# A change to a kernel

A Trainium2 kernel in Tile. Each change is traced through the code before it is run; then its result is given, and at the end why.

## The inputs

From the reference program:

~~~python
D_MODEL = 1024
BATCH = 1
SEQ = 1024
DEPTH = 1
CHUNK = 64
EPS = 1e-6
GLA_HEADS = 4
GLA_DK = 128
GLA_DV = 128
GLA_LOWRANK = 16
GLA_TAU = 16.0
GLA_QK = GLA_HEADS * GLA_DK
GLA_V = GLA_HEADS * GLA_DV
SGU_GROUPS = 4
SGU_GROUP_DIM = 128
SGU_BLOCK = 128
SGU_W = SGU_GROUPS * SGU_GROUP_DIM
PEER_HEADS = 8
PEER_DKEY = 256
PEER_NKEYS = 128
PEER_TOPK = 16
PEER_EXPERTS = PEER_NKEYS * PEER_NKEYS
PEER_TOKEN_BLOCK = 128
IN_COLS = (GLA_QK, GLA_QK, GLA_V, GLA_V, GLA_LOWRANK, SGU_W, SGU_W, D_MODEL, D_MODEL)
IN_WIDTH = sum(IN_COLS)
kernel_name = "hybrid_gla_sgu_peer_block"
_drawn_inputs = setup_inputs
def setup_inputs(seed: int = 0) -> dict:
    key = jax.random.key(seed)
    ks = jax.random.split(key, 24)
    f32 = jnp.float32
    L, D = DEPTH, D_MODEL
    nrm = lambda k, shape, scale: jax.random.normal(k, shape, f32) * scale
    return {
        "x": jax.random.normal(ks[0], (BATCH, SEQ, D), f32),
        "norm1_g": 1.0 + nrm(ks[1], (L, D), 0.02),
        "w_in": nrm(ks[2], (L, D, IN_WIDTH), D ** -0.5),
        "w_gate_up": nrm(ks[3], (L, GLA_LOWRANK, GLA_QK), GLA_LOWRANK ** -0.5),
        "b_gate": 1.0 + nrm(ks[4], (L, GLA_QK), 0.1),
        "gla_norm_g": 1.0 + nrm(ks[5], (L, GLA_V), 0.02),
        "sgu_ln_g": 1.0 + nrm(ks[6], (L, SGU_W), 0.02),
        "sgu_ln_b": nrm(ks[7], (L, SGU_W), 0.02),
        "sgu_w": nrm(ks[8], (L, SGU_GROUPS, SGU_BLOCK, SGU_BLOCK), 0.5 * SGU_BLOCK ** -0.5),
        "sgu_b": 1.0 + nrm(ks[9], (L, SGU_GROUPS, SGU_BLOCK), 0.02),
        "w_branch_a": nrm(ks[10], (L, GLA_V, D), GLA_V ** -0.5),
        "w_branch_b": nrm(ks[11], (L, SGU_W, D), SGU_W ** -0.5),
        "w_out": nrm(ks[12], (L, D, D), D ** -0.5),
        "norm2_g": 1.0 + nrm(ks[13], (L, D), 0.02),
        "peer_wq": nrm(ks[14], (L, D, PEER_HEADS * PEER_DKEY), D ** -0.5),
        "peer_k1": nrm(ks[15], (L, PEER_NKEYS, PEER_DKEY // 2), (PEER_DKEY // 2) ** -0.5),
        "peer_k2": nrm(ks[16], (L, PEER_NKEYS, PEER_DKEY // 2), (PEER_DKEY // 2) ** -0.5),
        "peer_u": nrm(ks[17], (L, PEER_EXPERTS, D), D ** -0.5),
        "peer_v": nrm(ks[18], (L, PEER_EXPERTS, D), PEER_HEADS ** -0.5),
        "final_g": 1.0 + nrm(ks[19], (D,), 0.02),
    }
def setup_inputs(seed=0):
    import zlib
    import numpy as np
    out = dict(_drawn_inputs(seed))
    spreads = {}
    factors = {'gla_norm_g': 64.664,
     'sgu_ln_g': 140.776,
     'sgu_ln_b': 138.804,
     'sgu_b': 65.345,
     'final_g': 22.737,
     'norm2_g': 20.09}
    for name, (base, spread) in spreads.items():
        noise = np.random.default_rng([zlib.crc32(name.encode()), seed]).standard_normal(out[name].shape)
        drawn = base * np.exp(spread * noise) if base else spread * noise
        out[name] = __import__('jax').numpy.asarray(drawn.astype(out[name].dtype))
    for name, factor in factors.items():
        out[name] = (out[name] * factor).astype(out[name].dtype)
    return out
~~~

## The kernel

This version passes the check below. Parts that the changes do not touch are left out, as marked.

~~~python
from contextlib import ExitStack
import concourse.bass as bass
import concourse.tile as tile
from concourse import mybir
from concourse.masks import make_identity
from concourse._compat import with_exitstack
F32 = mybir.dt.float32
F32R = mybir.dt.float32r
BF16 = mybir.dt.bfloat16
I32 = mybir.dt.int32
U32 = mybir.dt.uint32
AF = mybir.ActivationFunctionType
ALU = mybir.AluOpType
AX = mybir.AxisListType
PSUM = bass.MemoryType.PSUM
DRAM = bass.MemoryType.DRAM
P = 128
T = 1024
D = 1024
DC = D // P
NBLK = T // P
EPS = 1e-6
HEADS = 8
TOPK = 16
HK = HEADS * TOPK
NEG = -3.0e38
GROUPS = (3, 3, 2)
NGATHER = 1
GI = 3
TS = 64
TC = 16
RECTS = ((0, 1, 16), (1, 1, 8), (2, 2, 5), (4, 4, 3), (8, 8, 1))
NCAND = sum(na * nb for _, na, nb in RECTS)
CH_SV, CH_K, CH_V, CH_R, CH_SU, CH_Q, CH_GA, CH_GB = 0, 4, 8, 12, 16, 20, 24, 32
@with_exitstack
def block_kernel(ctx: ExitStack, tc: tile.TileContext, a, out):
    nc = tc.nc
    NA = sum(GROUPS[:NGATHER])
    NB = NBLK - NA
    TB = NB * P
    const = ctx.enter_context(tc.tile_pool(name="const", bufs=1))
    keep = ctx.enter_context(tc.tile_pool(name="keep", bufs=1))
    gat = ctx.enter_context(tc.tile_pool(name="gat", bufs=1))
    dram = ctx.enter_context(tc.tile_pool(name="dram", bufs=1, space=DRAM))
    pmm = ctx.enter_context(tc.tile_pool(name="pmm", bufs=4, space=PSUM))
    psm = ctx.enter_context(tc.tile_pool(name="psm", bufs=2, space=PSUM))
    pgv = ctx.enter_context(tc.tile_pool(name="pgv", bufs=1, space=PSUM))
    tkx = ctx.enter_context(ExitStack())
    tk = tkx.enter_context(tc.tile_pool(name="tk", bufs=2))
    ident = const.tile([P, P], F32, name="ident")
    make_identity(nc, ident)
    eps_t = const.tile([P, 1], F32, name="eps_t")
    nc.vector.memset(eps_t, EPS)
    iota_f = const.tile([P, P], F32, name="iota_f")
    nc.gpsimd.iota(iota_f, pattern=[[1, P]], base=0, channel_multiplier=0,
                   allow_small_or_imprecise_dtypes=True)
    h_d = [dram.tile([P, D], F32, name=f"h_d{b}") for b in range(NBLK)]
    n2_d = [dram.tile([P, D], F32, name=f"n2_d{b}") for b in range(NBLK)]
    s_d = [dram.tile([P, 2 * HEADS, P], F32, name=f"s_d{b}") for b in range(NBLK)]
    idx_f = [keep.tile([P, HK], F32, name=f"idx_f{b}") for b in range(NBLK)]
    gate = [keep.tile([P, HK], F32, name=f"gate{b}") for b in range(NBLK)]
    state0 = keep.tile([P, 4, P], F32, name="state", tag="state", bufs=2)
    nc.vector.memset(state0, 0.0)
    S = {"state": state0}
    def mm_ps(name):
        t = pmm.tile([P, 512], F32, name=name, tag="mm")
        return t
    def sm_ps(name):
        t = psm.tile([P, 512], F32, name=name, tag="sm")
        return t
    def rstd_of(pool, ss, scale, n, name):
        v = pool.tile([P, n], F32, name=name + "v", tag=name + "v", bufs=2)
        nc.vector.tensor_scalar(v, ss, scale, EPS, op0=ALU.mult, op1=ALU.add)
        s = pool.tile([P, n], F32, name=name + "s", tag=name + "s", bufs=2)
        nc.scalar.activation(s, v, AF.Sqrt)
        r = pool.tile([P, n], F32, name=name + "r", tag=name + "r", bufs=2)
        nc.vector.reciprocal(r, s)
        q = pool.tile([P, n], F32, name=name + "q", tag=name + "q", bufs=2)
# ... lines 79 to 83 left out
    def rms_rows(pool, x, g, o, name):
        ss = pool.tile([P, 1], F32, name=name + "ss", tag=name + "ss", bufs=2)
        nc.scalar.activation(o, x, AF.Square, accum_out=ss)
        r = rstd_of(pool, ss, 1.0 / D, 1, name)
        nc.vector.scalar_tensor_tensor(o, x, r, g, op0=ALU.mult, op1=ALU.mult)
    def transpose_split(src, hi, lo, nch):
        for c0 in range(0, nch, 4):
            ps = sm_ps("tp")
            for c in range(4):
                nc.tensor.transpose(ps[:, c * P:(c + 1) * P], src[:, (c0 + c) * P:(c0 + c + 1) * P], ident)
            pv = ps.rearrange("p (c t) -> p c t", c=4)
            nc.scalar.activation(hi[:, c0:c0 + 4, :], pv, AF.Copy)
            nc.vector.tensor_tensor(lo[:, c0:c0 + 4, :], pv, hi[:, c0:c0 + 4, :].bitcast(F32), op=ALU.subtract)
    def bcast_row(pool, src, n, name, tag=None):
        t = pool.tile([P, n], F32, name=name, tag=tag or name)
        nc.sync.dma_start(t, src.to_broadcast([P, n]))
        return t
    kT = const.tile([P, 2, P], F32, name="kT")
    nc.sync.dma_start(kT, a["kT"])
    def front(g0, nb, pump):
        TG = nb * P
        with ExitStack() as fx:
            fp = fx.enter_context(tc.tile_pool(name=f"fp{g0}", bufs=1))
            wp = fx.enter_context(tc.tile_pool(name=f"wp{g0}", bufs=2))
            wk = fx.enter_context(tc.tile_pool(name=f"wk{g0}", bufs=2))
            def load_w(src, c0, n):
                hi = wp.tile([P, DC, n * P], F32R, name="whi", tag="whi")
                lo = wp.tile([P, DC, n * P], F32R, name="wlo", tag="wlo")
                for j in range(n):
                    raw = wp.tile([P, DC, P], F32, name="wraw", tag="wraw", bufs=2)
                    nc.sync.dma_start(raw, src[c0 + j])
                    sl = slice(j * P, (j + 1) * P)
                    nc.scalar.activation(hi[:, :, sl], raw, AF.Copy)
                    nc.vector.tensor_tensor(lo[:, :, sl], raw, hi[:, :, sl].bitcast(F32), op=ALU.subtract)
                return hi, lo
            def mm3(ps, lh, ll, rh, rl, n, first=True, last=True):
                for c in range(n):
                    nc.tensor.matmul(ps, lh(c), rh(c), start=first and c == 0, stop=False)
                    nc.tensor.matmul(ps, lh(c), rl(c), start=False, stop=False)
                    nc.tensor.matmul(ps, ll(c), rh(c), start=False, stop=last and c == n - 1)
            g1 = bcast_row(fp, a["g1"], D, "g1", tag="grow")
            wga = fp.tile([17, 512], F32, name="wga")
            nc.sync.dma_start(wga, a["w_ga"])
            mask = fp.tile([P, P], F32, name="mask")
            dif = fp.tile([P, P], F32, name="dif")
# ... lines 129 to 132 left out
            ind = fp.tile([P, 2], F32, name="ind")
# ... lines 134 to 136 left out
            nh = fp.tile([P, DC, TG], F32R, name="nh", tag="nh")
            nl = fp.tile([P, DC, TG], F32R, name="nl", tag="nl")
            for b in range(nb):
                xr = wk.tile([P, D], F32, name="xr", tag="row", bufs=3)
                nc.sync.dma_start(xr, a["x"][(g0 + b) * P:(g0 + b + 1) * P, :])
                n1 = wk.tile([P, D], F32, name="n1", tag="row", bufs=3)
# ... lines 143 to 145 left out
            def proj_nat(c0, evac):
                for half in range(2):
                    hi, lo = load_w(a["wt"], c0 + 2 * half, 2)
                    for b in range(nb):
                        bl = slice(b * P, (b + 1) * P)
                        ps = mm_ps("pn")
                        mm3(ps[:, :256], lambda c: nh[:, c, bl], lambda c: nl[:, c, bl],
                            lambda c: hi[:, c, :], lambda c: lo[:, c, :], DC)
                        evac(b, half, ps[:, :256])
            def proj_tr(src, c0, n, evac, mh=None, ml=None):
                mh, ml = (nh, nl) if mh is None else (mh, ml)
                for c2 in range(0, n, 2):
                    hi, lo = load_w(src, c0 + c2, 2)
                    for j in range(2):
                        sl = slice(j * P, (j + 1) * P)
                        ps = mm_ps("pt")
                        mm3(ps[:, :TG], lambda c: hi[:, c, sl], lambda c: lo[:, c, sl],
                            lambda c: mh[:, c, :], lambda c: ml[:, c, :], DC)
                        evac(c2 + j, ps[:, :TG])
            ybh = fp.tile([P, 4, TG], F32R, name="ybh", tag="ya")
            ybl = fp.tile([P, 4, TG], F32R, name="ybl", tag="yb")
            yah = fp.tile([P, 4, TG], F32R, name="yah", tag="yc")
            yal = fp.tile([P, 4, TG], F32R, name="yal", tag="yd")
            with tc.tile_pool(name=f"sg{g0}", bufs=1) as sg:
                bs = sg.tile([1, 512], F32, name="bs")
                nc.sync.dma_start(bs, a["sgu_b"])
                wsp = sg.tile([P, 4, P], F32, name="wsp")
                nc.sync.dma_start(wsp, a["sgu_wT"])
                nc.vector.memset(wsp[64:128, :, 0:64], 0.0)
                ones1 = sg.tile([1, P], F32, name="ones1")
# ... lines 176 to 178 left out
                sv = [sg.tile([P, 512], F32, name=f"sv{b}") for b in range(nb)]
                proj_nat(CH_SV, lambda b, half, ps: nc.scalar.activation(
                    sv[b][:, half * 256:(half + 1) * 256], ps, AF.Gelu_apprx_tanh))
                su = sg.tile([P, 4, TG], F32, name="su")
                proj_tr(a["wt"], CH_SU, 4, lambda c, ps: nc.scalar.activation(
                    su[:, c, :], ps, AF.Gelu_apprx_tanh))
                for b in range(nb):
                    st = wk.tile([P, 6], F32, name="st", tag="st")
                    nc.vector.bn_stats(st, sv[b])
                    mv = wk.tile([P, 2], F32, name="mv", tag="mv")
                    nc.vector.bn_aggr(mv, st)
                    r = rstd_of(wk, mv[:, 1:2], 1.0, 1, "rv")
                    vn = wk.tile([P, 512], F32, name="vn", tag="w5", bufs=3)
# ... lines 192 to 200 left out
                    yb = wk.tile([P, 4, P], F32, name="yb", tag="w5", bufs=3)
# ... lines 202 to 205 left out
            with tc.tile_pool(name=f"gl{g0}", bufs=1) as gl:
                gout = bcast_row(gl, a["gla_g"], 512, "gout")
                nc.vector.tensor_scalar(gout, gout, 0.5, None, op0=ALU.mult)
                alr = gl.tile([17, TG], F32, name="alr")
                nc.vector.memset(alr, 1.0)
                wal = gl.tile([P, DC, 16], F32, name="wal")
                nc.sync.dma_start(wal, a["walr"])
                wah = wp.tile([P, DC, P], F32R, name="wah", tag="whi")
                wall = wp.tile([P, DC, P], F32R, name="wall", tag="wlo")
# ... lines 215 to 222 left out
                qT = gl.tile([P, 4, TG], F32, name="qT")
                proj_tr(a["wt"], CH_Q, 4, lambda c, ps: nc.scalar.activation(
                    qT[:, c, :], ps, AF.Copy, scale=float(P) ** -0.5))
                kn = [gl.tile([P, 512], F32, name=f"kn{b}") for b in range(nb)]
                vv = [gl.tile([P, 512], F32, name=f"vv{b}") for b in range(nb)]
                rs = [gl.tile([P, 512], F32, name=f"rs{b}") for b in range(nb)]
# ... lines 229 to 232 left out
                def r_evac(b, half, ps):
                    sl = slice(half * 256, (half + 1) * 256)
                    th = wk.tile([P, 256], F32, name="th", tag="th")
                    nc.scalar.activation(th, ps, AF.Tanh, scale=0.5)
                    nc.vector.scalar_tensor_tensor(rs[b][:, sl], th, 1.0, ps, op0=ALU.add, op1=ALU.mult)
                    nc.vector.tensor_tensor(rs[b][:, sl], rs[b][:, sl], gout[:, sl], op=ALU.mult)
                proj_nat(CH_R, r_evac)
                for b in range(nb):
# ... lines 241 to 243 left out
                    la = wk.tile([P, 512], F32, name="la", tag="w5", bufs=3)
# ... lines 245 to 250 left out
                    kd = wk.tile([P, 512], F32, name="kd", tag="w5", bufs=3)
# ... lines 252 to 254 left out
                    for h in range(4):
                        nc.tensor.matmul(tp[:, h * 2:h * 2 + 2], la[:, h * P:(h + 1) * P], ind,
                                         start=True, stop=True)
                    dec = wk.tile([P, 8], F32, name="dec", tag="dec")
                    nc.scalar.activation(dec, tp[:, 0:8], AF.Exp, scale=1.0 / 16.0)
                    op = sm_ps("op")
                    for ch in range(2):
                        c64 = slice(ch * 64, ch * 64 + 64)
                        kv = sm_ps("kv")
                        for h in range(4):
                            nc.tensor.matmul(kv[:, h * P:(h + 1) * P], kd[c64, h * P:(h + 1) * P],
                                             vv[b][c64, h * P:(h + 1) * P], start=True, stop=True)
                        new = keep.tile([P, 4, P], F32, name="state", tag="state", bufs=2)
                        for h in range(4):
                            nc.vector.scalar_tensor_tensor(new[:, h, :], S["state"][:, h, :],
                                                           dec[:, h * 2 + ch:h * 2 + ch + 1],
                                                           kv[:, h * P:(h + 1) * P], op0=ALU.mult, op1=ALU.add)
                        S["state"] = new
                        for h in range(4):
                            nc.tensor.matmul(op[c64, h * P:(h + 1) * P],
                                             qT[:, h, b * P + ch * 64:b * P + ch * 64 + 64], new[:, h, :],
                                             start=True, stop=True)
                    ss = wk.tile([P, 4], F32, name="oss", tag="oss")
                    ya = wk.tile([P, 512], F32, name="ya", tag="w5", bufs=3)
# ... lines 279 to 288 left out
            with tc.tile_pool(name=f"mg{g0}", bufs=1) as mg:
                mh = mg.tile([P, DC, TG], F32R, name="mh")
                ml = mg.tile([P, DC, TG], F32R, name="ml")
                for c2 in range(0, DC, 2):
                    tgs = {}
                    for br, base in ((0, CH_GA), (1, CH_GB)):
                        wh, wl = load_w(a["wt"], base + c2, 2)
                        for j in range(2):
                            sl = slice(j * P, (j + 1) * P)
                            pg = mm_ps("pg")
                            mm3(pg[:, :TG], lambda c: wh[:, c, sl], lambda c: wl[:, c, sl],
                                lambda c: nh[:, c, :], lambda c: nl[:, c, :], DC)
                            tg = wk.tile([P, TG], F32, name="tg", tag="tg", bufs=5)
# ... lines 302 to 318 left out
                ht = [fp.tile([P, D], F32, name=f"ht{b}", tag="y" + "abc"[b]) for b in range(nb)]
# ... lines 320 to 326 left out
                        ps = mm_ps("po")
# ... lines 328 to 332 left out
                n2h = fp.tile([P, DC, TG], F32R, name="n2h", tag="nh")
                n2l = fp.tile([P, DC, TG], F32R, name="n2l", tag="nl")
                for b in range(nb):
                    bl = slice(b * P, (b + 1) * P)
                    nc.sync.dma_start(h_d[g0 + b], ht[b])
                    n2 = wk.tile([P, D], F32, name="n2", tag="row", bufs=3)
# ... lines 339 to 341 left out
            def q_evac(c, ps):
                h, half = divmod(c, 2)
                qp = wk.tile([P, TG], F32, name="qp", tag="tg", bufs=5)
# ... lines 345 to 349 left out
                sc = wk.tile([P, nb, P], F32, name="sc", tag="tg", bufs=5)
# ... lines 351 to 355 left out
    def top16(v, ix, s):
        n = s.shape[-1]
        nc.vector.max(v[:, 0:8], s)
        nc.vector.max_index(ix[:, 0:8], v[:, 0:8], s)
        s2 = tk.tile([P, P], F32, name="s2")
        nc.vector.match_replace(out=s2[:, :n], in_to_replace=v[:, 0:8], in_values=s, imm_value=NEG)
        nc.vector.max(v[:, 8:16], s2[:, :n])
        nc.vector.max_index(ix[:, 8:16], v[:, 8:16], s2[:, :n])
    def topk_steps(b):
        vals = tk.tile([P, HK], F32, name="vals")
        for h in range(HEADS):
            s = tk.tile([P, 2, P], F32, name="s")
            nc.sync.dma_start(s, s_d[b][:, 2 * h:2 * h + 2, :])
            v = tk.tile([P, 2, TOPK], F32, name="v")
            ix = tk.tile([P, 2, TOPK], U32, name="ix")
            for half in range(2):
                top16(v[:, half, :], ix[:, half, :], s[:, half, :])
            x = tk.tile([P, 2, TOPK], F32, name="xf")
            nc.vector.tensor_scalar(x[:, 0, :], ix[:, 0, :], 128.0, None, op0=ALU.mult)
            nc.vector.tensor_copy(x[:, 1, :], ix[:, 1, :])
            cd = tk.tile([P, NCAND], F32, name="cd")
            ci = tk.tile([P, NCAND], F32, name="ci")
            o = 0
            for a0, na, nbb in RECTS:
                for dst, p in ((cd, v), (ci, x)):
                    sh = [P, na, nbb]
                    nc.vector.tensor_tensor(
                        dst[:, o:o + na * nbb].rearrange("p (i j) -> p i j", i=na),
                        p[:, 0, a0:a0 + na].unsqueeze(2).to_broadcast(sh),
                        p[:, 1, 0:nbb].unsqueeze(1).to_broadcast(sh), op=ALU.add)
                o += na * nbb
            yield 2.5
            pos = tk.tile([P, TOPK], U32, name="pos")
            top16(vals[:, h * TOPK:(h + 1) * TOPK], pos, cd)
            pf = tk.tile([P, TOPK], F32, name="pf")
            nc.vector.tensor_copy(pf, pos)
            for k in range(TOPK):
                junk = tk.tile([P, NCAND], F32, name="junk")
                nc.vector.scalar_tensor_tensor(
                    junk, iota_f[:, :NCAND], pf[:, k:k + 1], ci, op0=ALU.is_equal,
                    op1=ALU.mult, accum_out=idx_f[b][:, h * TOPK + k:h * TOPK + k + 1])
            yield 2.5
        g = gate[b].rearrange("p (h k) -> p h k", h=HEADS)
        vb = vals.rearrange("p (h k) -> p h k", h=HEADS)
        nc.vector.tensor_tensor(g, vb, vb[:, :, 0:1].to_broadcast([P, HEADS, TOPK]), op=ALU.subtract)
        nc.scalar.activation(gate[b], gate[b], AF.Exp)
        sm = tk.tile([P, HEADS], F32, name="sm")
        nc.vector.tensor_reduce(sm, g, axis=AX.X, op=ALU.add)
        rc = tk.tile([P, HEADS], F32, name="rc")
        nc.vector.reciprocal(rc, sm)
        nc.vector.tensor_tensor(g, g, rc.unsqueeze(2).to_broadcast([P, HEADS, TOPK]), op=ALU.mult)
        yield 1.0
    def finish(pool, b, acc, fg):
        o = pool.tile([P, D], F32, name="fo", tag="fo", bufs=2)
        rms_rows(pool, acc, fg, o, "rf")
        nc.sync.dma_start(out[b * P:(b + 1) * P, :], o)
    wz = [gat.tile([P, 4, 64], F32, name=f"wz{r}") for r in range(2)]
    for r in range(2):
        nc.vector.memset(wz[r], 0.0)
    def gather_steps():
        ws = {}
        def u_steps(b):
            ii = gat.tile([P, HK], I32, name="ii", bufs=2)
            nc.vector.tensor_copy(ii, idx_f[b])
            n2 = gat.tile([P, D], F32, name="gn2")
            nc.sync.dma_start(n2, n2_d[b])
            hv = gat.tile([P, HK], F32, name="hv", bufs=2)
            for k in range(HK):
                u = gat.tile([P, D], F32, name="gu", bufs=3)
                nc.gpsimd.indirect_dma_start(out=u, out_offset=None, in_=a["pu"],
                                             in_offset=bass.IndirectOffsetOnAxis(ap=ii[:, k:k + 1], axis=0))
                nc.vector.scalar_tensor_tensor(u, u, 1.0, n2, op0=ALU.mult, op1=ALU.mult,
                                               accum_out=hv[:, k:k + 1])
                yield 1.46
            w = gat.tile([P, HK], F32, name="w")
            nc.scalar.activation(w, hv, AF.Gelu_apprx_tanh)
            nc.vector.tensor_tensor(w, w, gate[b], op=ALU.mult)
            tp = sm_ps("wtp")
            nc.tensor.transpose(tp[:, 0:P], idx_f[b], ident)
            nc.tensor.transpose(tp[:, P:2 * P], w, ident)
            iT = gat.tile([P, P], I32, name="iT", bufs=2)
            nc.scalar.activation(iT, tp[:, 0:P], AF.Copy)
            wT = gat.tile([P, 32, 4], F32, name="wT", bufs=2)
            nc.scalar.activation(wT.rearrange("p t g -> p g t"), tp[:, P:2 * P].rearrange("p (g t) -> p g t", g=4),
                                 AF.Copy)
            ws[b] = (iT, wT)
            yield 0
        def v_steps(b):
            iT, wT = ws[b]
            acc = pgv.tile([P, 2, 512], F32, name="gacc")
            for r in range(32):
                z = wz[r % 2]
                nc.scalar.activation(z[:, :, 31:32], wT[:, r, :].unsqueeze(2), AF.Copy)
                for g in range(4):
                    v = gat.tile([P, D], F32, name="gv", bufs=3)
                    t = 32 * g + r
                    nc.gpsimd.indirect_dma_start(out=v, out_offset=None, in_=a["pv"],
                                                 in_offset=bass.IndirectOffsetOnAxis(ap=iT[:, t:t + 1], axis=0))
                    for dh in range(2):
                        nc.tensor.matmul(acc[32 * g:32 * g + 32, dh, :], z[:, g, 31 - r:63 - r],
                                         v[:, dh * 512:(dh + 1) * 512], start=r == 0, stop=r == 31,
                                         tile_position=(0, 32 * g))
                    yield 1.46
            res = gat.tile([P, D], F32, name="gres", tag="gu", bufs=3)
            nc.sync.dma_start(res, h_d[b])
            nc.vector.tensor_tensor(res, res, acc.rearrange("p a d -> p (a d)"), op=ALU.add)
            nc.sync.dma_start(h_d[b], res)
            yield 0
        yield from u_steps(0)
        for b in range(NA):
            its = [v_steps(b)] + ([u_steps(b + 1)] if b + 1 < NA else [])
            while its:
                for it in list(its):
                    try:
                        yield next(it)
                    except StopIteration:
                        its.remove(it)
    bg = []
    def pump(us):
        for task in list(bg):
            task[2] += us * task[1]
            while task[2] > 0:
                c = next(task[0], None)
                if c is None:
                    bg.remove(task)
                    break
                task[2] -= c
    def drain():
        while bg:
            pump(100.0)
    def dense(pump):
        g_d = [dram.tile([P, P, TS], F32, name=f"g_d{s}") for s in range(TB // TS)]
        with tc.tile_pool(name="gc", bufs=2) as gc:
            iota_b = gc.tile([P, P], BF16, name="iota_b", bufs=1)
            nc.vector.tensor_copy(iota_b, iota_f)
            iota_t = gc.tile([P, P, TC], BF16, name="iota_t", bufs=1)
            nc.vector.tensor_copy(iota_t, iota_b.unsqueeze(2).to_broadcast([P, P, TC]))
            for bb in range(NB):
                b = NA + bb
                iq = gc.tile([P, HK], I32, name="iq")
                nc.vector.tensor_copy(iq, idx_f[b])
                i1 = gc.tile([P, HK], I32, name="i1")
                nc.vector.tensor_single_scalar(i1, iq, 7, op=ALU.arith_shift_right)
                nc.vector.tensor_single_scalar(iq, iq, 127, op=ALU.bitwise_and)
                f1 = gc.tile([P, HK], F32, name="f1")
                nc.vector.tensor_copy(f1, i1)
                f2 = gc.tile([P, HK], F32, name="f2")
                nc.vector.tensor_copy(f2, iq)
                tp = sm_ps("gtp")
                for c, src in enumerate((f1, f2, gate[b])):
                    nc.tensor.transpose(tp[:, c * P:(c + 1) * P], src, ident)
                tT = gc.tile([P, 3, P], F32, name="tT")
                nc.scalar.activation(tT, tp[:, :384].rearrange("p (c t) -> p c t", c=3), AF.Copy)
                iT = gc.tile([P, 2, P], BF16, name="iT")
                nc.vector.tensor_copy(iT, tT[:, 0:2, :])
                gb = gc.tile([P, 3, P], BF16, name="gb")
                rem = tT[:, 2, :]
                for m in range(3):
                    nc.vector.tensor_copy(gb[:, m, :], rem)
                    if m < 2:
                        r2 = gc.tile([P, P], F32, name=f"gr{m}")
                        nc.vector.tensor_tensor(r2, rem, gb[:, m, :], op=ALU.subtract)
                        rem = r2
                for s in range(P // TS):
                    Gt = gc.tile([P, P, TS], F32, name="Gt", bufs=1)
                    for t0 in range(0, TS, TC):
                        tsl = slice(s * TS + t0, s * TS + t0 + TC)
                        sh = [P, P, TC]
                        p2 = gc.tile(sh, BF16, name="p2")
                        nc.vector.tensor_tensor(p2, iota_t, iT[:, 1, tsl].unsqueeze(1).to_broadcast(sh),
                                                op=ALU.is_equal)
                        p1 = gc.tile(sh, BF16, name="p1")
                        nc.vector.tensor_tensor(p1, iota_t, iT[:, 0, tsl].unsqueeze(1).to_broadcast(sh),
                                                op=ALU.is_equal)
                        pg = []
                        for m in range(3):
                            q = gc.tile(sh, BF16, name=f"pg{m}")
                            nc.vector.tensor_tensor(q, p1, gb[:, m, tsl].unsqueeze(1).to_broadcast(sh), op=ALU.mult)
                            pg.append(q)
                        for t4 in range(0, TC, 4):
                            ps = mm_ps("gps")
                            for tt in range(4):
                                for m in range(3):
                                    nc.tensor.matmul(ps[:, tt * P:(tt + 1) * P], p2[:, :, t4 + tt],
                                                     pg[m][:, :, t4 + tt], start=m == 0, stop=m == 2)
                            nc.scalar.activation(Gt[:, :, t0 + t4:t0 + t4 + 4].rearrange("p i t -> p t i"),
                                                 ps.rearrange("p (t i) -> p t i", t=4), AF.Copy)
                        pump(0.35 * TC)
                    nc.sync.dma_start(g_d[bb * (P // TS) + s], Gt)
        NS = TB // TS
        TP = TB // 2 if TB > 512 else TB
        NP = TB // TP
        with tc.tile_pool(name="dn", bufs=1) as dn:
            nh = dn.tile([P, DC, TB], F32R, name="dnh")
            nl = dn.tile([P, DC, TB], F32R, name="dnl")
            acc = [dn.tile([P, D], F32, name=f"dacc{b}") for b in range(NB)]
            for bb in range(NB):
                n2 = dn.tile([P, D], F32, name="dn2", tag="raw", bufs=3)
                nc.sync.dma_start(n2, n2_d[NA + bb])
                bl = slice(bb * P, (bb + 1) * P)
                transpose_split(n2, nh[:, :, bl], nl[:, :, bl], DC)
                nc.sync.dma_start(acc[bb], h_d[NA + bb])
            def split(dst, src):
                raw = dn.tile([P, D], F32, name="raw", tag="raw", bufs=3)
                nc.sync.dma_start(raw, src)
                hi = dn.tile([P, D], F32R, name=dst + "h", tag=dst + "h", bufs=2 if dst == "u" else GI + 1)
                lo = dn.tile([P, D], F32R, name=dst + "l", tag=dst + "l", bufs=2 if dst == "u" else GI + 1)
                nc.scalar.activation(hi, raw, AF.Copy)
                nc.vector.tensor_tensor(lo, raw, hi.bitcast(F32), op=ALU.subtract)
                return hi, lo
            def h_phase(i, G, gi):
                uh, ul = split("u", a["ut"][i])
                A = dn.tile([P, TB], F32, name="A", bufs=2)
                ah = dn.tile([P, TB], F32R, name="ah", bufs=GI + 1)
                al = dn.tile([P, TB], F32R, name="al", bufs=GI + 1)
                for p in range(NP):
                    ts_ = slice(p * TP, (p + 1) * TP)
                    ps = mm_ps("hp")
                    for c in range(DC):
                        cs = slice(c * P, (c + 1) * P)
                        nc.tensor.matmul(ps[:, :TP], uh[:, cs], nh[:, c, ts_], start=c == 0, stop=False)
                        nc.tensor.matmul(ps[:, :TP], uh[:, cs], nl[:, c, ts_], start=False, stop=False)
                        nc.tensor.matmul(ps[:, :TP], ul[:, cs], nh[:, c, ts_], start=False, stop=c == DC - 1)
                    nc.scalar.activation(A[:, ts_], ps[:, :TP], AF.Gelu_apprx_tanh)
                Av = A.rearrange("p (s t) -> p s t", t=TS)
                nc.vector.tensor_tensor(Av, Av, G[:, :, gi, :], op=ALU.mult)
                nc.scalar.activation(ah, A, AF.Copy)
                nc.vector.tensor_tensor(al, A, ah.bitcast(F32), op=ALU.subtract)
                vh, vl = split("v", a["pv"][i * P:(i + 1) * P, :])
                return ah, al, vh, vl
            def v_phase(group):
                for b in range(NB):
                    bl = slice(b * P, (b + 1) * P)
                    for dh in range(2):
                        ds_ = slice(dh * 512, (dh + 1) * 512)
                        ps = mm_ps("vp")
                        n = len(group)
                        for x, (ah, al, vh, vl) in enumerate(group):
                            nc.tensor.matmul(ps, ah[:, bl], vh[:, ds_], start=x == 0, stop=False)
                            nc.tensor.matmul(ps, ah[:, bl], vl[:, ds_], start=False, stop=False)
                            nc.tensor.matmul(ps, al[:, bl], vh[:, ds_], start=False, stop=x == n - 1)
                        nc.vector.tensor_tensor(acc[b][:, ds_], acc[b][:, ds_], ps, op=ALU.add)
            prev, cur = None, []
            for i in range(P):
                if i % 2 == 0:
                    G = dn.tile([P, NS, 2, TS], F32, name="G", bufs=2)
                    for s in range(NS):
                        nc.sync.dma_start(G[:, s], g_d[s][:, i:i + 2, :])
                cur.append(h_phase(i, G, i % 2))
                if len(cur) == 1 and prev is not None:
                    v_phase(prev)
                if len(cur) == GI or i == P - 1:
                    prev, cur = cur, []
                pump(13)
            v_phase(prev)
            for b in range(NB):
                nc.sync.dma_start(h_d[NA + b], acc[b])
    def chain(*its):
        for it in its:
            yield from it
    g0 = 0
    for gi, nb in enumerate(GROUPS):
        front(g0, nb, pump)
        if gi < NGATHER:
            def a_work(bs, last):
                for b in bs:
                    yield from topk_steps(b)
                if last:
                    bg.append([gather_steps(), 0.5, 0.0])
            bg.append([a_work(range(g0, g0 + nb), gi == NGATHER - 1), 1.0, 0.0])
        else:
            bg.append([chain(*[topk_steps(b) for b in range(g0, g0 + nb)]), 1.0, 0.0])
        g0 += nb
    while len(bg) > 1 or not bg:
        pump(1.0)
    tkx.close()
    if NB:
        bg[0][1] = 0.72
        dense(pump)
    drain()
    with tc.tile_pool(name="fin", bufs=2) as fin:
        fg = bcast_row(fin, a["gf"], D, "fg")
        for b in list(range(NA, NBLK)) + list(range(NA)):
            x = fin.tile([P, D], F32, name="fx")
            nc.sync.dma_start(x, h_d[b])
            finish(fin, b, x, fg)
def layouts(i):
    import numpy as np
    def c(x):
        return np.ascontiguousarray(x)
    def chunks(w):
        n = w.shape[1] // P
        return c(w.reshape(DC, P, n, P).transpose(2, 1, 0, 3))
    r = {k: np.asarray(v) for k, v in i.items()}
    w = r["w_in"][0]
    q, k, v, rr, al, su, sv, ga, gb = np.split(w, np.cumsum([512, 512, 512, 512, 16, 512, 512, 1024])[:8], axis=1)
# ... lines 652 to 675 left out
def kernel(**inputs):
# ... lines 677 to 680 left out
    for name, x in layouts(inputs).items():
        arrays["in_" + name] = x
        args[name] = nc.dram_tensor("in_" + name, x.shape, mybir.dt.from_np(x.dtype), kind="ExternalInput").ap()
    y = nc.dram_tensor("out_y", (T, D), F32, kind="ExternalOutput").ap()
# ... lines 685 to 689 left out
~~~

## The check

Each version is built for the chip and then run in the instruction-level simulator with its race detector on. The run must end, and the outputs must be finite and agree with the reference within bounds. A version can fail by a data race, a semaphore race, a deadlock, NaN or inf, wrong values, a read of memory that it has not written, or a refusal by the build. The simulator fills memory that was never written with NaN and refuses most reads of bytes that still belong to an earlier tile. Tile gives a tile its slot at its first write; tiles of one tag take their slots in the order in which the code first writes them, while other ready work may be reordered; a deadlock over slots is found when the kernel is built.

## Change 1, to the kernel above

~~~diff
--- before.py
+++ after.py
@@ -24,29 +24,32 @@
 TOPK = 16
 HK = HEADS * TOPK
 NEG = -3.0e38
-GROUPS = (3, 3, 2)
-NGATHER = 1
+GROUPS = ((3, "d"), (2, "d"), (3, "g"))
 GI = 3
-TS = 64
-TC = 16
+GVB = 6
+RATE_TOPK = 0.8
+RATE_SCAT = 0.9
+RATE_GATHER = 0.85
 RECTS = ((0, 1, 16), (1, 1, 8), (2, 2, 5), (4, 4, 3), (8, 8, 1))
 NCAND = sum(na * nb for _, na, nb in RECTS)
 CH_SV, CH_K, CH_V, CH_R, CH_SU, CH_Q, CH_GA, CH_GB = 0, 4, 8, 12, 16, 20, 24, 32
 @with_exitstack
 def block_kernel(ctx: ExitStack, tc: tile.TileContext, a, out):
     nc = tc.nc
-    NA = sum(GROUPS[:NGATHER])
-    NB = NBLK - NA
+    kinds = [k for n, k in GROUPS for _ in range(n)]
+    DB = [b for b in range(NBLK) if kinds[b] == "d"]
+    GB = [b for b in range(NBLK) if kinds[b] == "g"]
+    NB = len(DB)
     TB = NB * P
     const = ctx.enter_context(tc.tile_pool(name="const", bufs=1))
     keep = ctx.enter_context(tc.tile_pool(name="keep", bufs=1))
-    gat = ctx.enter_context(tc.tile_pool(name="gat", bufs=1))
+    tk = ctx.enter_context(tc.tile_pool(name="tk", bufs=1))
     dram = ctx.enter_context(tc.tile_pool(name="dram", bufs=1, space=DRAM))
     pmm = ctx.enter_context(tc.tile_pool(name="pmm", bufs=4, space=PSUM))
     psm = ctx.enter_context(tc.tile_pool(name="psm", bufs=2, space=PSUM))
     pgv = ctx.enter_context(tc.tile_pool(name="pgv", bufs=1, space=PSUM))
-    tkx = ctx.enter_context(ExitStack())
-    tk = tkx.enter_context(tc.tile_pool(name="tk", bufs=2))
+    fx0 = ctx.enter_context(ExitStack())
+    fr = fx0.enter_context(tc.tile_pool(name="fr", bufs=1))
     ident = const.tile([P, P], F32, name="ident")
     make_identity(nc, ident)
     eps_t = const.tile([P, 1], F32, name="eps_t")
@@ -57,9 +60,17 @@
     h_d = [dram.tile([P, D], F32, name=f"h_d{b}") for b in range(NBLK)]
     n2_d = [dram.tile([P, D], F32, name=f"n2_d{b}") for b in range(NBLK)]
     s_d = [dram.tile([P, 2 * HEADS, P], F32, name=f"s_d{b}") for b in range(NBLK)]
-    idx_f = [keep.tile([P, HK], F32, name=f"idx_f{b}") for b in range(NBLK)]
-    gate = [keep.tile([P, HK], F32, name=f"gate{b}") for b in range(NBLK)]
-    state0 = keep.tile([P, 4, P], F32, name="state", tag="state", bufs=2)
+    idx_f, gate = {}, {}
+    for b in range(NBLK):
+        pool = fr if b in DB else keep
+        idx_f[b] = pool.tile([P, HK], F32, name=f"idx_f{b}")
+        gate[b] = pool.tile([P, HK], F32, name=f"gate{b}")
+    g_d = {b: dram.tile([P * P, P], F32, name=f"g_d{b}") for b in DB}
+    col = const.tile([P, 1], F32, name="col")
+    nc.gpsimd.iota(col, pattern=[[0, 1]], base=0, channel_multiplier=1, allow_small_or_imprecise_dtypes=True)
+    zero = fr.tile([P, D], F32, name="zero")
+    nc.vector.memset(zero, 0.0)
+    state0 = fr.tile([P, 4, P], F32, name="state", tag="state", bufs=2)
     nc.vector.memset(state0, 0.0)
     S = {"state": state0}
     def mm_ps(name):
@@ -264,7 +275,7 @@
                         for h in range(4):
                             nc.tensor.matmul(kv[:, h * P:(h + 1) * P], kd[c64, h * P:(h + 1) * P],
                                              vv[b][c64, h * P:(h + 1) * P], start=True, stop=True)
-                        new = keep.tile([P, 4, P], F32, name="state", tag="state", bufs=2)
+                        new = fr.tile([P, 4, P], F32, name="state", tag="state", bufs=2)
                         for h in range(4):
                             nc.vector.scalar_tensor_tensor(new[:, h, :], S["state"][:, h, :],
                                                            dec[:, h * 2 + ch:h * 2 + ch + 1],
@@ -405,21 +416,40 @@
         nc.vector.reciprocal(rc, sm)
         nc.vector.tensor_tensor(g, g, rc.unsqueeze(2).to_broadcast([P, HEADS, TOPK]), op=ALU.mult)
         yield 1.0
+    def zero_steps():
+        for b in DB:
+            gv = g_d[b].rearrange("(p r) t -> p (r t)", p=P)
+            for q in range(4):
+                n = P * P // 4
+                nc.sync.dma_start(gv[:, q * n:(q + 1) * n].rearrange("p (r e) -> p r e", e=D),
+                                  zero.unsqueeze(1).to_broadcast([P, n // D, D]))
+                yield 6.0
+    def scatter_steps(bs):
+        sx = {}
+        for b in bs:
+            sx[b] = fr.tile([P, HK], I32, name="sx", tag="sx", bufs=3)
+            nc.vector.tensor_scalar(sx[b], idx_f[b], float(P), col, op0=ALU.mult, op1=ALU.add)
+        for k in range(HK):
+            for b in bs:
+                nc.gpsimd.indirect_dma_start(out=g_d[b].rearrange("e (t o) -> (e t) o", o=1),
+                                             out_offset=bass.IndirectOffsetOnAxis(ap=sx[b][:, k:k + 1], axis=0),
+                                             in_=gate[b][:, k:k + 1], in_offset=None, compute_op=ALU.add)
+                yield 1.05
     def finish(pool, b, acc, fg):
         o = pool.tile([P, D], F32, name="fo", tag="fo", bufs=2)
         rms_rows(pool, acc, fg, o, "rf")
         nc.sync.dma_start(out[b * P:(b + 1) * P, :], o)
-    wz = [gat.tile([P, 4, 64], F32, name=f"wz{r}") for r in range(2)]
-    for r in range(2):
-        nc.vector.memset(wz[r], 0.0)
-    def gather_steps():
+    def gather_steps(gat):
         ws = {}
+        wz = [gat.tile([P, 4, 64], F32, name=f"wz{r}") for r in range(2)]
+        for r in range(2):
+            nc.vector.memset(wz[r], 0.0)
         def u_steps(b):
             ii = gat.tile([P, HK], I32, name="ii", bufs=2)
             nc.vector.tensor_copy(ii, idx_f[b])
             n2 = gat.tile([P, D], F32, name="gn2")
             nc.sync.dma_start(n2, n2_d[b])
-            hv = gat.tile([P, HK], F32, name="hv", bufs=2)
+            hv = gat.tile([P, HK], F32, name="hv")
             for k in range(HK):
                 u = gat.tile([P, D], F32, name="gu", bufs=3)
                 nc.gpsimd.indirect_dma_start(out=u, out_offset=None, in_=a["pu"],
@@ -446,24 +476,32 @@
             for r in range(32):
                 z = wz[r % 2]
                 nc.scalar.activation(z[:, :, 31:32], wT[:, r, :].unsqueeze(2), AF.Copy)
+                vs = []
                 for g in range(4):
-                    v = gat.tile([P, D], F32, name="gv", bufs=3)
+                    v = gat.tile([P, D], F32, name="gv", bufs=GVB)
                     t = 32 * g + r
                     nc.gpsimd.indirect_dma_start(out=v, out_offset=None, in_=a["pv"],
                                                  in_offset=bass.IndirectOffsetOnAxis(ap=iT[:, t:t + 1], axis=0))
-                    for dh in range(2):
+                    vs.append(v)
+                    if g < 3:
+                        yield 1.46
+                for dh in range(2):
+                    for g in range(4):
                         nc.tensor.matmul(acc[32 * g:32 * g + 32, dh, :], z[:, g, 31 - r:63 - r],
-                                         v[:, dh * 512:(dh + 1) * 512], start=r == 0, stop=r == 31,
+                                         vs[g][:, dh * 512:(dh + 1) * 512], start=r == 0, stop=r == 31,
                                          tile_position=(0, 32 * g))
-                    yield 1.46
+                yield 1.46
             res = gat.tile([P, D], F32, name="gres", tag="gu", bufs=3)
             nc.sync.dma_start(res, h_d[b])
             nc.vector.tensor_tensor(res, res, acc.rearrange("p a d -> p (a d)"), op=ALU.add)
             nc.sync.dma_start(h_d[b], res)
             yield 0
-        yield from u_steps(0)
-        for b in range(NA):
-            its = [v_steps(b)] + ([u_steps(b + 1)] if b + 1 < NA else [])
+        def tu_steps(b):
+            yield from topk_steps(b)
+            yield from u_steps(b)
+        yield from tu_steps(GB[0])
+        for b in GB:
+            its = [v_steps(b)] + ([tu_steps(b + 1)] if b + 1 in GB else [])
             while its:
                 for it in list(its):
                     try:
@@ -484,65 +522,6 @@
         while bg:
             pump(100.0)
     def dense(pump):
-        g_d = [dram.tile([P, P, TS], F32, name=f"g_d{s}") for s in range(TB // TS)]
-        with tc.tile_pool(name="gc", bufs=2) as gc:
-            iota_b = gc.tile([P, P], BF16, name="iota_b", bufs=1)
-            nc.vector.tensor_copy(iota_b, iota_f)
-            iota_t = gc.tile([P, P, TC], BF16, name="iota_t", bufs=1)
-            nc.vector.tensor_copy(iota_t, iota_b.unsqueeze(2).to_broadcast([P, P, TC]))
-            for bb in range(NB):
-                b = NA + bb
-                iq = gc.tile([P, HK], I32, name="iq")
-                nc.vector.tensor_copy(iq, idx_f[b])
-                i1 = gc.tile([P, HK], I32, name="i1")
-                nc.vector.tensor_single_scalar(i1, iq, 7, op=ALU.arith_shift_right)
-                nc.vector.tensor_single_scalar(iq, iq, 127, op=ALU.bitwise_and)
-                f1 = gc.tile([P, HK], F32, name="f1")
-                nc.vector.tensor_copy(f1, i1)
-                f2 = gc.tile([P, HK], F32, name="f2")
-                nc.vector.tensor_copy(f2, iq)
-                tp = sm_ps("gtp")
-                for c, src in enumerate((f1, f2, gate[b])):
-                    nc.tensor.transpose(tp[:, c * P:(c + 1) * P], src, ident)
-                tT = gc.tile([P, 3, P], F32, name="tT")
-                nc.scalar.activation(tT, tp[:, :384].rearrange("p (c t) -> p c t", c=3), AF.Copy)
-                iT = gc.tile([P, 2, P], BF16, name="iT")
-                nc.vector.tensor_copy(iT, tT[:, 0:2, :])
-                gb = gc.tile([P, 3, P], BF16, name="gb")
-                rem = tT[:, 2, :]
-                for m in range(3):
-                    nc.vector.tensor_copy(gb[:, m, :], rem)
-                    if m < 2:
-                        r2 = gc.tile([P, P], F32, name=f"gr{m}")
-                        nc.vector.tensor_tensor(r2, rem, gb[:, m, :], op=ALU.subtract)
-                        rem = r2
-                for s in range(P // TS):
-                    Gt = gc.tile([P, P, TS], F32, name="Gt", bufs=1)
-                    for t0 in range(0, TS, TC):
-                        tsl = slice(s * TS + t0, s * TS + t0 + TC)
-                        sh = [P, P, TC]
-                        p2 = gc.tile(sh, BF16, name="p2")
-                        nc.vector.tensor_tensor(p2, iota_t, iT[:, 1, tsl].unsqueeze(1).to_broadcast(sh),
-                                                op=ALU.is_equal)
-                        p1 = gc.tile(sh, BF16, name="p1")
-                        nc.vector.tensor_tensor(p1, iota_t, iT[:, 0, tsl].unsqueeze(1).to_broadcast(sh),
-                                                op=ALU.is_equal)
-                        pg = []
-                        for m in range(3):
-                            q = gc.tile(sh, BF16, name=f"pg{m}")
-                            nc.vector.tensor_tensor(q, p1, gb[:, m, tsl].unsqueeze(1).to_broadcast(sh), op=ALU.mult)
-                            pg.append(q)
-                        for t4 in range(0, TC, 4):
-                            ps = mm_ps("gps")
-                            for tt in range(4):
-                                for m in range(3):
-                                    nc.tensor.matmul(ps[:, tt * P:(tt + 1) * P], p2[:, :, t4 + tt],
-                                                     pg[m][:, :, t4 + tt], start=m == 0, stop=m == 2)
-                            nc.scalar.activation(Gt[:, :, t0 + t4:t0 + t4 + 4].rearrange("p i t -> p t i"),
-                                                 ps.rearrange("p (t i) -> p t i", t=4), AF.Copy)
-                        pump(0.35 * TC)
-                    nc.sync.dma_start(g_d[bb * (P // TS) + s], Gt)
-        NS = TB // TS
         TP = TB // 2 if TB > 512 else TB
         NP = TB // TP
         with tc.tile_pool(name="dn", bufs=1) as dn:
@@ -551,10 +530,10 @@
             acc = [dn.tile([P, D], F32, name=f"dacc{b}") for b in range(NB)]
             for bb in range(NB):
                 n2 = dn.tile([P, D], F32, name="dn2", tag="raw", bufs=3)
-                nc.sync.dma_start(n2, n2_d[NA + bb])
+                nc.sync.dma_start(n2, n2_d[DB[bb]])
                 bl = slice(bb * P, (bb + 1) * P)
                 transpose_split(n2, nh[:, :, bl], nl[:, :, bl], DC)
-                nc.sync.dma_start(acc[bb], h_d[NA + bb])
+                nc.sync.dma_start(acc[bb], h_d[DB[bb]])
             def split(dst, src):
                 raw = dn.tile([P, D], F32, name="raw", tag="raw", bufs=3)
                 nc.sync.dma_start(raw, src)
@@ -565,7 +544,7 @@
                 return hi, lo
             def h_phase(i, G, gi):
                 uh, ul = split("u", a["ut"][i])
-                A = dn.tile([P, TB], F32, name="A", bufs=2)
+                A = dn.tile([P, TB], F32, name="A", bufs=1)
                 ah = dn.tile([P, TB], F32R, name="ah", bufs=GI + 1)
                 al = dn.tile([P, TB], F32R, name="al", bufs=GI + 1)
                 for p in range(NP):
@@ -577,7 +556,7 @@
                         nc.tensor.matmul(ps[:, :TP], uh[:, cs], nl[:, c, ts_], start=False, stop=False)
                         nc.tensor.matmul(ps[:, :TP], ul[:, cs], nh[:, c, ts_], start=False, stop=c == DC - 1)
                     nc.scalar.activation(A[:, ts_], ps[:, :TP], AF.Gelu_apprx_tanh)
-                Av = A.rearrange("p (s t) -> p s t", t=TS)
+                Av = A.rearrange("p (s t) -> p s t", t=P)
                 nc.vector.tensor_tensor(Av, Av, G[:, :, gi, :], op=ALU.mult)
                 nc.scalar.activation(ah, A, AF.Copy)
                 nc.vector.tensor_tensor(al, A, ah.bitcast(F32), op=ALU.subtract)
@@ -598,9 +577,9 @@
             prev, cur = None, []
             for i in range(P):
                 if i % 2 == 0:
-                    G = dn.tile([P, NS, 2, TS], F32, name="G", bufs=2)
-                    for s in range(NS):
-                        nc.sync.dma_start(G[:, s], g_d[s][:, i:i + 2, :])
+                    G = dn.tile([P, NB, 2, P], F32, name="G", bufs=2)
+                    for s in range(NB):
+                        nc.sync.dma_start(G[:, s], g_d[DB[s]].rearrange("(i j) t -> j i t", i=P)[:, i:i + 2, :])
                 cur.append(h_phase(i, G, i % 2))
                 if len(cur) == 1 and prev is not None:
                     v_phase(prev)
@@ -609,33 +588,27 @@
                 pump(13)
             v_phase(prev)
             for b in range(NB):
-                nc.sync.dma_start(h_d[NA + b], acc[b])
+                nc.sync.dma_start(h_d[DB[b]], acc[b])
     def chain(*its):
         for it in its:
             yield from it
+    bg.append([zero_steps(), 0.5, 0.0])
     g0 = 0
-    for gi, nb in enumerate(GROUPS):
+    for nb, kind in GROUPS:
         front(g0, nb, pump)
-        if gi < NGATHER:
-            def a_work(bs, last):
-                for b in bs:
-                    yield from topk_steps(b)
-                if last:
-                    bg.append([gather_steps(), 0.5, 0.0])
-            bg.append([a_work(range(g0, g0 + nb), gi == NGATHER - 1), 1.0, 0.0])
-        else:
-            bg.append([chain(*[topk_steps(b) for b in range(g0, g0 + nb)]), 1.0, 0.0])
+        if kind == "d":
+            bs = range(g0, g0 + nb)
+            bg.append([chain(*[topk_steps(b) for b in bs], scatter_steps(bs)), RATE_SCAT, 0.0])
         g0 += nb
-    while len(bg) > 1 or not bg:
-        pump(1.0)
-    tkx.close()
-    if NB:
-        bg[0][1] = 0.72
+    drain()
+    fx0.close()
+    with tc.tile_pool(name="gat", bufs=1) as gat:
+        bg.append([gather_steps(gat), RATE_GATHER, 0.0])
         dense(pump)
-    drain()
+        drain()
     with tc.tile_pool(name="fin", bufs=2) as fin:
         fg = bcast_row(fin, a["gf"], D, "fg")
-        for b in list(range(NA, NBLK)) + list(range(NA)):
+        for b in DB + GB:
             x = fin.tile([P, D], F32, name="fx")
             nc.sync.dma_start(x, h_d[b])
             finish(fin, b, x, fg)
~~~

### Trace

1. The hunks, in order.
 - Constants: `GROUPS` becomes (3,"d"),(2,"d"),(3,"g"). `TS`, `TC` and `NGATHER` go, and `GVB = 6` and three rates arrive.
 - Setup: `DB`=[0..4], `GB`=[5,6,7], NB=5, TB=640. Pool `tk` has bufs=1, pool `fr` is new, and `gat` opens later.
 - `idx_f`/`gate` are split between `fr` and `keep`. New are `g_d[b]` [16384,128], `col`, `zero`, and `state` in `fr`.
 - `front`: `state` comes from `fr`.
 - `zero_steps` and `scatter_steps` (tag `sx`, bufs=3) are new.
 - `gather_steps(gat)`: `wz` is created inside, `hv` has one slot, `gv` six, the matmuls are regrouped, and `tu_steps` is added.
 - `dense`: the one-hot build goes. `A` has one slot, `G` is [P,5,2,128], and indices go through `DB`.
 - Driver: new task list, `drain()`, `fx0.close()`, then `gat`.

2. Index arithmetic. Each token has `idx_f` = 128·i + j, at most 16383. `tensor_scalar(sx[b], idx_f[b], float(P), col, ...)` gives e·128+p, at most 16383·128+127 = 2097151. That is below 2^24, so the fp32 computation is exact and the I32 write is exact. `col` comes from an iota with channel multiplier 1, so it holds p. It is a [P,1] fp32 operand. It is legal, and written before `front` starts.

3. Scatter target. `"e (t o) -> (e t) o"` gives [2097152,1], and row e·128+p is g_d[e,p]. Are indices repeated within one DMA? The Trainium skill (DMA page) says duplicates in one scatter lose addends. Here p differs in every partition, so all 128 addresses differ. Across two k, a token may pick one expert in two heads and hit the same word again. The same page warns that accumulates of the same bytes need a semaphore wait between them. Every scatter to `g_d[b]` writes the same DRAM tile, so Tile's write-after-write tracking puts that wait there. The DMA is issued from gpsimd, which that page requires for accumulation.

4. Zero before add. `gv` is [128,16384]. Slice q covers 4096 columns, viewed as [128,4,1024], and the source is `zero` repeated 4 times. Four q cover all bytes, and `zero` is memset at setup. Could a scatter be emitted before its zero DMA? The zero task heads the list at rate 0.5 and 6.0 per yield. The 12th DMA (end of b=2) is emitted once credit passes 66, at 132 pumped. The first group's top-k costs 3·(8·5+1)=123, so at rate 0.9 its first scatter comes at least 136.7 pumped units after its append. Zeroing for blocks 0..2 is therefore ahead. Blocks 3, 4 need credit above 114, which is 228 pumped. The second group adds 82/0.9=91 after its own append, on top of what both fronts pump. That leaves 137 to come from the two fronts together. The pump calls in `front` are left out, so their totals rest on an estimate (step 6).

5. Slots of `sx`. Group 1 holds three. Group 2's `sx[3]` may be written in code order while group 1 is still scattering. Does that close a cycle? The writer of `sx[3]` waits for the scatters reading `sx[0]`. Those need only `sx[0]`, `gate[0]` and `g_d[0]`, none of which comes from group 2. They can be scheduled, so there is no cycle.

6. `tk` at bufs=1. Can two top-k streams interleave? If b=3 starts while b=2 is mid-way, b=3's `cd` waits to be consumed by `top16(vals...)`. The `vals` slot is held by b=2, whose next head needs `cd`: a cycle. So group 1's 123 units must be finished in the second `front`, 137 pumped. In `dense`, `pump(13)` per i stands against 24·640 + 30·512 = 30720 streamed columns, 12.8 µs at 2.4 GHz, so pumping seems to match PE time. For nb=2 the front streams about: natural projections 98304, transposed ones 147456, branches 49152, output 49152, queries 98304. That is about 442000 columns, or 184 µs. If the left-out calls follow the same rule, 184 exceeds 137 and the streams do not overlap. Together with the first front it also covers blocks 3 and 4 in step 4. This stays an estimate. The third group adds no top-k task, and `tu_steps` runs one block at a time.

7. Space in `dense`, in bytes per partition.
 - `dn`: nh+nl 40960, acc 20480, raw 12288, u 16384, v 32768, A 2560, ah+al 20480, G 10240; sum 156160.
 - `gat`: wz 2048, ii 1024, gn2 4096, hv 512, gu 12288, w 512, iT 1024, wT 1024, gv 24576; sum 47104.
 - `tk`, with NCAND=54 padded to 224: 512+512+1024+3·128+3·224+2·64+2·32 = 3296.
 - `keep`: 6·512 = 3072. `const`: 512+512+1024+32+32 = 2112.
 - The total is 211744. The Trainium skill (SBUF page) leaves 224−16, about 208 KiB. It fits by about 1,100, a thin margin.
 - During `front`, the removed `gat` (35328) and the halved `tk` outweigh `zero` 4096, `sx` 1536 and `col`.

8. Pool order. `fr` is the last SBUF pool before the front pools and closes after them. Its readers are top-k, scatter, zeroing and `state`, all emitted by `drain()` before `fx0.close()`. Blocks 5..7 have `idx_f` and `gate` in `keep`, so `tu_steps` may write them later. `gat` encloses both `dense` and the final `drain()`, so the generator never uses a closed pool.

9. The gather's matmuls. Four `gv` tiles are held per r out of six slots; r=0 fills 0..3, and r=1 takes 4, 5 and then 0, 1 once the r=0 matmuls end. Those matmuls do not depend on r=1. Output quadrant 32g in bank dh has its own `start=r == 0`. The PSUM page gives the zero region as bank × written quadrants, so g=1's start leaves g=0's bits alone. The column tiles share row tile 0, so the different-row-tile collision does not arise. Middle trip r=16: z[:, g, 15:47] puts column 31 at output 16, correct. Trip r=31: z[:, g, 0:32] puts it at 31. `wz` is zeroed on the generator's first step, before any write of column 31.

10. `hv` with one slot: block b's `hv` is last read by the Gelu before block b+1's `u_steps` begins. `ws[b+1]` is set before `v_steps(b+1)` runs, since `its` must empty first. `gres` takes a `gu` slot in code order and needs only `acc` and `h_d`. PSUM is 4+2+2 = 8 banks.

11. Reading `G`. `"(i j) t -> j i t"` gives partition j, rows i and i+1, 128 tokens: [128,2,128] into `G[:, s]`. The removed code put `idx & 127` on partitions and `idx >> 7` on the free axis, the same mapping. `Av` is [P,5,128] and matches `G[:, :, gi, :]`. Trip i=126 reads rows 126, 127, in bounds. Unchosen experts read the written zeros. All scatters precede this in the code, and the read-after-write on `g_d` is tracked.

12. `A` with one slot: the next trip's Gelu waits for `ah` and `al` of this one, which do not depend on it. `acc` and `h_d` use `DB[b]` = b, and the `fin` loop covers `DB + GB`, all eight blocks.

13. Weighing. No certain fault was found. The remaining risks are the overlap of step 6, a deadlock if the unseen pump amounts are small, and the roughly 1,100 spare bytes. The riskiest new access is the accumulating scatter into `g_d[b]`. It is closed by `op1=ALU.add` with `col`, which makes addresses unique, and by the tracked writes to one tile per block. The forecast is a pass.

Verdict before the run: it passes the check (chance of passing: 75 in 100).

### Result

The version deadlocked.

~~~text
DeadlockException: Deadlock detected!
Tile vals_8212 (needed by I-8245, InstMax from kernel.py::369) is waiting for a slot of tag 'vals' (without tag= or offset=, a tile's tag is its name) of pool 'tk' (bufs=1); all of that tag's slots are held by vals_7561.
Tile s_8345 (needed by I-8346, InstDMACopy from kernel.py::379) is waiting for a slot of tag 's' (without tag= or offset=, a tile's tag is its name) of pool 'tk' (bufs=1); all of that tag's slots are held by s_8285.
Tile cd_8304 (needed by I-8308, InstTensorTensor from kernel.py::393) is waiting for a slot of tag 'cd' (without tag= or offset=, a tile's tag is its name) of pool 'tk' (bufs=1); all of that tag's slots are held by cd_8232.
Tile G_15790 (needed by I-15791, InstDMACopy from kernel.py::582) is waiting for a slot of tag 'G' (without tag= or offset=, a tile's tag is its name) of pool 'dn' (bufs=2); all of that tag's slots are held by G_14780, G_15250.
Tile A_15042 (needed by I-15070, InstActivation from kernel.py::558) is waiting for a slot of tag 'A' (without tag= or offset=, a tile's tag is its name) of pool 'dn' (bufs=1); all of that tag's slots are held by A_14792.
Tile vh_15862 (needed by I-15864, InstActivation from kernel.py::542) is waiting for a slot of tag 'vh' (without tag= or offset=, a tile's tag is its name) of pool 'dn' (bufs=4); all of that tag's slots are held by vh_14852, vh_15102, vh_15322, vh_15577.
Tile hp_15520 (needed by I-15521, InstMatmult from kernel.py::555) is waiting for a slot of tag 'mm' of pool 'pmm' (bufs=4); all of that tag's slots are held by hp_15045, hp_15071, hp_15265, hp_15291.
Tile uh_15903 (needed by I-15905, InstActivation from kernel.py::542) is waiting for a slot of tag 'uh' (without tag= or offset=, a tile's tag is its name) of pool 'dn' (bufs=2); all of that tag's slots are held by uh_15513, uh_15798.
[cut]
~~~

## Trying a fix

Step 6 describes this cycle but expected it not to occur. In 'tk' (bufs=1), vals_8212 belongs to the later stream and waits on vals_7561; cd_8304 waits on cd_8232. G, A and hp stall downstream. Group 2 must wait for group 1, whatever `front` pumps.

~~~diff
--- before.py
+++ after.py
@@ -593,4 +593,10 @@
         for it in its:
             yield from it
+    done = [0]
+    def d_work(bs):
+        while done[0] < bs[0]:
+            yield 1.0
+        yield from chain(*[topk_steps(b) for b in bs], scatter_steps(bs))
+        done[0] = bs[-1] + 1
     bg.append([zero_steps(), 0.5, 0.0])
     g0 = 0
@@ -599,5 +605,5 @@
         if kind == "d":
             bs = range(g0, g0 + nb)
-            bg.append([chain(*[topk_steps(b) for b in bs], scatter_steps(bs)), RATE_SCAT, 0.0])
+            bg.append([d_work(bs), RATE_SCAT, 0.0])
         g0 += nb
     drain()
~~~

Group 2 only yields until `done[0]` reaches 3, so no two top-k streams share `tk`. Waiting yields cost 1.0, so `pump` and `drain()` end. Group 1 needs about 526 credits, 584 pumped, past the 228 that zeroing needs, so blocks 3 and 4 are zeroed before their scatters. No space is added. The roughly 1,100 spare bytes and the untested accumulating scatter, which the deadlock hid, remain the main risks. Chance of passing: 77 in 100.

The patched version passed the check.

The run confirms that holding group 2 back removes the deadlock; the patched version was not run on a chip. The patch cures the fault but adds more order than needed: "Group 2 must wait for group 1" holds for top-k alone, yet `done[0]` is set after the scatters. In code order that gives up the overlap of group 2's top-k with group 1's scatters. Setting `done[0]` between the two would suffice for `tk`.

## Why change 1 failed

The deciding rule is in the message: `tk` has `bufs=1`, so each tag has one slot, held until its tile's last use is done. `pump` advances every task in `bg`, and nothing in the failing version kept the two groups' `topk_steps` apart; the gather's top-k starts after `drain()`. The earlier kernel gave `tk` `bufs=2`, room for two streams, and advanced top-k at rate 1.0.

On a chip. The build stops while the instructions are being ordered, so no program exists and nothing reaches a chip.

The trace in hindsight. Step 6 went wrong. It named this cycle, then dismissed it with "pumping seems to match PE time" and "184 exceeds 137". The listed columns add up to about 442000, though several of the loops they count are among the left-out lines. The unchecked part was carrying the `pump(13)` rate of `dense` over to `front`. Nothing printed guaranteed 136.7 units in the second front. What was printed is an unguarded append to `bg`, a `pump` that runs all tasks, and a pool cut to `bufs=1`.

Step 4 leaned on the same estimate for zeroing blocks 3 and 4 before their scatters. That was a second open risk, which no run showed as a failure. In the patched version group 2 starts only after group 1's top-k and scatters, which leaves the zeroing task ample credit without the estimate. Step 13 did list the overlap as a remaining risk, but it still forecast a pass and turned its attention to the scatter.

To carry over. When a change cuts a pool to one slot per tag while generators that hold its tiles across a `yield` are advanced together from one task list, look for a structural guarantee that only one runs at a time. An estimate of pumped time does not close that question.
